# A change to a kernel

A Trainium2 kernel in raw Bass. Each change is traced through the code before it is run; then its result is given, and at the end why.

## The inputs

From the reference program:

~~~python
D_MODEL = 1024
BATCH = 1
SEQ = 256
DEPTH = 1
CHUNK = 64
D_RNN = 1280
H_RNN = 16
RNN_BLOCK = D_RNN // H_RNN
CONV_A = 4
LRU_C = 8.0
H_ATT = 16
HEAD_DIM = 64
D_ATT = H_ATT * HEAD_DIM
Q_BLOCK = 128
D_FF = 3 * D_MODEL
CONV_F = 3
N_BRANCH = 2
D_IN = 2 * D_RNN + 3 * D_ATT + H_ATT + N_BRANCH * D_MODEL
RMS_EPS = 1e-6
DEPTH_2 = 2
N_MIXERS = 2
N_A_LAYERS = (DEPTH_2 + 1) // 2
N_B_LAYERS = DEPTH_2 // 2
HGRN_EXPAND = 128
HGRN_HEADS = D_MODEL // HGRN_EXPAND
HGRN_FDIM = HGRN_HEADS * HGRN_EXPAND
HGRN_IDIM = D_MODEL // HGRN_HEADS
HGRN_CHUNK = 64
ATTN_HEADS = 8
ATTN_HEAD_DIM = D_MODEL // ATTN_HEADS
MOBA_BLOCK = 256
MOBA_TOPK = 3
MOBA_QCHUNK = 32
REL_BUCKETS = 32
REL_MAX_DISTANCE = 1024
D_FF_2 = -(-(8 * D_MODEL) // (3 * 256)) * 256
_drawn_inputs = setup_inputs
def setup_inputs(seed=0):
    out = dict(first_inputs(seed))
    for name, value in second_inputs(seed + 1).items():
        if name != "x":
            out[name + "_2"] = value
    return out
def setup_inputs(seed=0):
    import zlib
    import numpy as np
    out = dict(_drawn_inputs(seed))
    spreads = {}
    factors = {'b_rg_a': 8.0,
     'b_rg_x': 8.0,
     'b_merge': 8.0,
     'conv_f_b': 5.976,
     'norm_mix_2': 6.742,
     'norm_ffn_2': 4.567,
     'hgrn_lb_logits_2': 8.0,
     'hgrn_out_norm_2': 8.0,
     'final_norm_2': 2.832}
    for name, (base, spread) in spreads.items():
        noise = np.random.default_rng([zlib.crc32(name.encode()), seed]).standard_normal(out[name].shape)
        drawn = base * np.exp(spread * noise) if base else spread * noise
        out[name] = __import__('jax').numpy.asarray(drawn.astype(out[name].dtype))
    for name, factor in factors.items():
        out[name] = (out[name] * factor).astype(out[name].dtype)
    return out
~~~

## The kernel

This version passes the check below. Parts that the changes do not touch are left out, as marked.

~~~python
from contextlib import ExitStack
import concourse.bass as bass
from concourse import mybir
F32 = mybir.dt.float32
F32R = mybir.dt.float32r
I32 = mybir.dt.int32
ACT = mybir.ActivationFunctionType
ALU = mybir.AluOpType
AX = mybir.AxisListType
P = 128
S = 256
D = 1024
C = D // P
D_RNN = 1280
R = D_RNN // P
RNN_BLOCK = 80
H_FOX, DH_FOX = 16, 64
H_MOBA, DH_MOBA = 8, 128
BUCKETS = 32
F1 = 3 * D // P
F2 = 2816 // P
EPS = 1e-6
LRU_C = 8.0
NEG = -1.0e30
BLK = 8
RING = 4
BANKS = 4
HI_AHEAD, LO_AHEAD = 4, 3
PHASES = [("xa", R, R), ("v", C, C), ("gates", 8, 0), ("ga", R, R), ("qk", 2 * C, 2 * C), ("sa", C, C), ("sb", C, C),
# ... lines 30 to 33 left out
PART, TILE = {}, {}
# ... lines 35 to 38 left out
PARTS, TILES = _p, _t
GATE_IN = [[0, 1], [0, 1, 2], [1, 2, 3], [2, 3, 4], [3, 4]]
GATE_PARTS = [[0, 1, 2], [3, 4]]
COLS, NCOL = {}, 0
# ... lines 43 to 48 left out
EXT = 3 * P
LEVELS = 8
UNITS = 82
def build(nc, stream, par_d, x_d, wf_d, table_d, onehot_d, ident_d, mask_d, lmask_d, out_d):
    scr = nc.dram_tensor("bias_rows", [H_MOBA, P, EXT], F32, kind="Internal")
    with ExitStack() as ctx:
        def sb(name, shape, dt=F32):
            return ctx.enter_context(nc.sbuf_tensor(name, shape, dt))
        def sem(name):
            return ctx.enter_context(nc.semaphore(name))
# ... lines 59 to 63 left out
        u_hi = sb("u_hi", [P, F1, S], F32R)
        u_lo = sb("u_lo", [P, F1, S], F32R)
        F = sb("work", [P, UNITS, S])
        par = sb("par", [P, NCOL])
        der = sb("derived", [P, 66])
        ident = sb("ident", [P, P])
# ... lines 70 to 75 left out
        ncum = sb("ncum", [H_FOX, S])
        cum_t = sb("cum_t", [P, 2, H_FOX])
        bank = [ctx.enter_context(nc.psum_tensor(f"bank{i}", [P, 512], F32)) for i in range(8)]
        def flat(ap):
            return ap.rearrange("p u t -> p (u t)")
        X = F[:, 52:60, :]
        RSTD = F[:, 81, :]
        SQT, ACC, SQL = F[:, 24, :], F[:, 25, :], F[:, 26, :]
        M = F[:, 12:20, :]
        SQ, HT = F[:, 60:68, :], F[:, 32:40, :]
        ext = flat(F[0:H_MOBA, 60:62, :])[:, 0:EXT]
        onehot = flat(F[0:BUCKETS, 44:46, :])[:, 0:EXT]
        table = F[0:BUCKETS, 46, 0:H_MOBA]
        XA, GA, XC = F[:, 0:10, :], F[:, 0:10, :], F[:, 10:20, :]
        Q, K, V = F[:, 20:28, :], F[:, 28:36, :], F[:, 36:44, :]
        WF_HI, WF_LO = (u[:, 2 * R + 2, 0:C * H_FOX] for u in (u_hi, u_lo))
        CUM_HI, CUM_LO = u_hi[0:H_FOX, 2 * R, :], u_lo[0:H_FOX, 2 * R, :]
        EYE_R = u_hi[0:H_FOX, 2 * R + 1, 0:H_FOX]
        SGA, SGB = F[:, 44:52, :], F[:, 52:60, :]
        RG, IG, ASQ = F[:, 60:70, :], F[:, 70:80, :], F[:, 48:50, :]
        PRA, PRB = F[:, 70:78, :], F[:, 0:8, :]
        UB, YB, GB, PB, GR = F[:, 0:4, :], F[:, 4:8, :], F[:, 8:10, :], F[:, 10:12, :], F[:, 0:2, :]
        FG, CUM, KK, QS = F[:, 0:8, :], F[:, 8:16, :], F[:, 16:24, :], F[:, 24:32, :]
        INP, OG = F[:, 32:40, :], F[:, 40:48, :]
        LM = flat(F[:, 48:52, :]).bitcast(I32).rearrange("p (l t) -> p l t", l=LEVELS)
        EB = [F[:, 0:8, :], F[:, 60:68, :]]
        PD = F[:, 68:76, :].rearrange("p u (z t) -> p (u z) t", z=2)
        PX = F[:, 76:80, :].rearrange("p u (z t) -> p (u z) t", z=2)
        ONES_ROW = F[:, 80, :]
        OC, OH = F[:, 8:16, :], F[:, 16:24, :]
        MQ, MK, MV = F[:, 0:8, :], F[:, 8:16, :], F[:, 32:40, :]
        BIAS = flat(F[:, 68:80, :]).rearrange("p (h e) -> p h e", h=H_MOBA)
        def col(name, c=0):
            return par[:, COLS[name] + c:COLS[name] + c + 1]
        def dcol(name, e):
            return par[:, bass.ds(e + COLS[name], 1)]
        D_SP, D_NSP, D_LB, D_1LB, D_T, D_E, D_EPS = 0, 10, 20, 28, 36, 46, 63
        touch = der[:, 62:63]
        RCOL = der[:, 64:66]
        landed = [sem(f"part_landed{i}") for i in range(RING)]
        hi_ready, lo_ready = sem("hi_ready"), sem("lo_ready")
        part_done, evacuated = sem("part_done"), sem("evacuated")
        x_in = [sem(f"x_half_in{i}") for i in range(2)]
        par_in, wf_in, tab_in, cst_in, x_back, lm_in, bias_in = (
            sem(n) for n in ("par_in", "wf_in", "table_in", "const_in", "x_back", "lmask_in", "bias_in"))
        ext_out, out_done = sem("bias_rows_out"), sem("out_done")
        ones_ready = sem("ones_ready")
        sq_ready, stat_done, rms_ready, rstd_ready = (
            sem(n) for n in ("square_ready", "stat_done", "rms_ready", "rstd_ready"))
        ht_ready, hh_ready, hl_ready, x_ready = sem("h_ready"), sem("h_hi_ready"), sem("h_lo_ready"), sem("x_ready")
        post_t, post_pool = sem("post_scaled"), sem("post_scaled_by_pool")
        ext_mm, ext_ready = sem("bias_rows_made"), sem("bias_rows_ready")
        act_step, dve_step, pool_step = sem("act_step"), sem("dve_step"), sem("pool_step")
        der_ready, sp_ln, lb_exp = sem("derived_ready"), sem("softplus_ln"), sem("lb_exp")
        f_mm, f_ln, cum_ready, cumt_mm, cumt_ready, cum_split = (
            sem(n) for n in ("f_mm", "f_ln", "cum_ready", "cum_t_mm", "cum_t_ready", "cum_split"))
        tap_done, taps_done, xch_ready, xcl_ready = (
            sem(n) for n in ("tap_done", "taps_done", "xc_hi_ready", "xc_lo_ready"))
        gates_evac, ix_done, tanh_done, decay_done, gain_done, root_done, scan_done, ya_done, yah, yal = (
            sem(n) for n in ("gates_evac", "ix_done", "tanh_done", "decay_done", "gain_done", "root_done",
                             "scan_done", "ya_done", "ya_hi_ready", "ya_lo_ready"))
        s_mm, s_evac, mx_done, negmax, exp_done, rsum_done, p_ready, pt_mm, pt_copied, pv_mm, y_hi, y_lo = (
            sem(n) for n in ("scores_mm", "scores_evac", "max_done", "negmax_ready", "exp_done", "rsum_ready",
                             "probs_ready", "probs_t_mm", "probs_t_copied", "pv_mm", "y_hi_ready", "y_lo_ready"))
        merged, mh, ml = sem("merged"), sem("merged_hi"), sem("merged_lo")
        pair_free, gate_ready, uh_ready, ul_ready = (
            sem(n) for n in ("pair_free", "gate_ready", "u_hi_ready", "u_lo_ready"))
        f_ready, k_ready, logf_ready, hcum_ready = sem("f_ready"), sem("k_ready"), sem("logf_ready"), sem("hcum_ready")
# ... lines 144 to 159 left out
        def lin(i, m, c):
            return c if isinstance(i, int) else i * m + c
        class Chain:
            def __init__(self, eng, s):
                self.eng, self.s, self.n = eng, s, 0
            def wait(self, ins):
                ins.then_inc(self.s, 1)
                self.n += 1
                self.eng.wait_ge(self.s, self.n)
        NORMS = {n: i for i, n in enumerate(["mix", "post", "ffn", "post2", "n0", "o", "f0", "n1", "f1", "final"])}
        X_SRC = {"ffn": (x_ready, 0), "n0": (x_ready, C), "f0": (x_ready, 2 * C), "n1": (evacuated, TILE["down1"]),
                 "f1": (evacuated, TILE["mo"]), "final": (evacuated, TILE["down2"])}
        PAIR_SUMS = ["mix", "ffn", "n0"]
        POOL_SUMS = ["post", "post2", "o", "f0", "n1", "f1", "final"]
        LAST_BY_ACT = ["post", "post2", "final"]
        NEXT = {"mix": "mix_pre", "ffn": "ffn_pre", "n0": "norm_mix", "f0": "norm_ffn", "n1": "norm_mix",
                "f1": "norm_ffn"}
        GAIN0 = {"mix": 0, "ffn": 0, "n0": 0, "f0": 0, "n1": C, "f1": C}
        SCANS = {}
        for t in range(R):
            SCANS.setdefault(H_FOX + 5 + (2 * t + 1) // 3, []).append(t)
        H_COUNT = {n: 8 * i for i, n in enumerate(["mix", "ffn", "n0", "f0", "n1", "f1"])}
# ... lines 182 to 190 left out
            def load(i, c):
                sp.wait_ge(lo_ready, lin(i, RING, c) - RING + 1)
                src = (stream[bass.ds(lin(i, RING, c), 1), :, :].rearrange("o p f -> p (o f)")
                       if not isinstance(i, int) else stream[c])
                sp.dma_start(raw[:, c % RING, :], src).then_inc(landed[c % RING], 16)
# ... lines 196 to 201 left out
        def _(act):
            A = nc.scalar.activation
            def hi(i, m, c):
                if isinstance(i, int) and c >= PARTS:
                    return
                slot = c % RING
                act.wait_ge(landed[slot], lin(i, 16 * m // RING, 16 * (c // RING + 1)))
                A(w_hi[:, slot, :], raw[:, slot, :], ACT.Copy).then_inc(hi_ready, 1)
            def multiplied(c, i=0, m=0):
                act.wait_ge(part_done, lin(i, m, c + 1))
            def out_of(t):
                return bank[t % BANKS][:, 0:S]
            def rms(norm, columns=False):
                act.wait_ge(stat_done, NORMS[norm] + 1)
                A(RSTD, bank[4][:, 0:S], ACT.Sqrt, scale=1.0 / D, bias=der[:, D_EPS:D_EPS + 1]).then_inc(rms_ready, 1)
                if columns:
                    A(RCOL, bank[4][:, S:S + 2], ACT.Sqrt, scale=1.0 / D,
                      bias=der[:, D_EPS:D_EPS + 1]).then_inc(col_rms, 1)
            def split(norm, c):
                if norm == "mix":
                    act.wait_ge(x_in[2 * c // C], 16)
                else:
                    act.wait_ge(X_SRC[norm][0], X_SRC[norm][1] + c + 1)
                A(h_hi[:, c, :], X[:, c, :], ACT.Copy, scale=col(NEXT[norm], GAIN0[norm] + c)).then_inc(hh_ready, 1)
                if norm in ("ffn", "n0"):
                    A(SQ[:, c, :], X[:, c, :], ACT.Square).then_inc(sq_ready, 1)
# ... lines 228 to 272 left out
            def logarithms():
                act.wait_ge(act_step, 5)
                A(az, az, ACT.Ln, bias=1.0).then_inc(f_ln, 1)
                A(der[:, D_SP:D_SP + R], e_lam, ACT.Ln, bias=1.0).then_inc(sp_ln, 1)
            lam, e_lam = par[:, COLS["lam"]:COLS["lam"] + R], der[:, D_T:D_T + R]
            z, az = att_s[0:H_FOX, 0, 0:S], att_s[0:H_FOX, 1, 0:S]
            def token_pair(name, n, dst, scale):
                multiplied(PART[name] + n + 1)
                for tok in range(2):
                    src = out_of(TILE[name] + n + tok)
                    A(dst[:, 4 * tok + n // 2, :], src, ACT.Copy, scale=scale[:, tok:tok + 1]).then_inc(evacuated, 1)
                for j in range(2):
                    hi(0, 0, PART[name] + n + j + HI_AHEAD)
# ... lines 286 to 303 left out
            def lru_decay(t):
                act.wait_ge(ix_done, t + 1)
                act.wait_ge(gates_evac, R + t + 1)
                A(XC[:, t, :], RG[:, t, :], ACT.Tanh, scale=der[:, D_SP + t:D_SP + t + 1]).then_inc(tanh_done, 1)
                act.wait_ge(tanh_done, t + 1)
                A(RG[:, t, :], RG[:, t, :], ACT.Exp, scale=der[:, D_NSP + t:D_NSP + t + 1]).then_inc(decay_done, 1)
# ... lines 310 to 314 left out
            def lru_gelu():
                act.wait_ge(ga_normed, R)
                A(GA, GA, ACT.Gelu_apprx_tanh).then_inc(gelu_done, 1)
            def lru_root():
                act.wait_ge(gain_done, R)
                A(XC, XC, ACT.Sqrt).then_inc(root_done, 1)
            def lru_out(t):
                act.wait_ge(ya_done, t + 1)
                A(u_hi[:, R + t, :], GA[:, t, :], ACT.Copy).then_inc(yah, 1)
            def exps(n):
                b = n % 2
                act.wait_ge(negmax, n + 1)
                for j, (a, e) in enumerate([(0, P), (P, EXT)]):
                    A(att_s[:, b, a:e], att_s[:, b, a:e], ACT.Exp, bias=stat_s[:, b, 2 + j:3 + j],
                      accum_out=stat_s[:, b, 4 + j:5 + j]).then_inc(exp_done, 1)
            def copy_pt(n):
                act.wait_ge(pt_mm, n + 1)
                if n >= 2:
                    act.wait_ge(pv_mm, n - 1)
                A(att_pt[:, n % 2, :], bank[6][:, 0:EXT], ACT.Copy).then_inc(pt_copied, 1)
            def head_out(n, t):
                act.wait_ge(pv_mm, n + 1)
                A(u_hi[:, t, :], bank[7][:, 0:S], ACT.Copy).then_inc(y_hi, 1)
            def merge_gate(n):
                act.wait_ge(evacuated, TILE["sa"] + n + 1)
                dst = (SGA if n < C else SGB)[:, n % C, :]
                A(dst, dst, ACT.Sigmoid, bias=col("b_merge", n)).then_inc(sg_ready, 1)
# ... lines 342 to 455 left out
            def feed(name, per, norm):
                for j in range(per * C):
                    multiplied(PART[name] + j)
                    if j < per * C - 1:
                        hi(0, 0, PART[name] + j + HI_AHEAD)
                    if j % per == per - 1:
                        split(norm, j // per)
                hi(0, 0, PART[name] + per * C - 1 + HI_AHEAD)
            def swiglu(name):
                with act.Fori(0, 2 * F2 // 4) as i:
                    A(touch, touch, ACT.Silu)
                    for j in range(4):
                        multiplied(PART[name] + j, i, 4)
                        if j % 2:
                            act.wait_ge(evacuated, lin(i, 4, TILE[name] + j))
                            A(GB[:, j // 2, :], GR[:, j // 2, :], ACT.Silu).then_inc(gate_ready, 1)
                        hi(i, 4, PART[name] + j + HI_AHEAD)
# ... lines 473 to 528 left out
        def _(dve):
            v = nc.vector
            chain = Chain(dve, dve_step)
            def lo(i, m, c):
                if isinstance(i, int) and c >= PARTS:
                    return
                slot = c % RING
                dve.wait_ge(hi_ready, lin(i, m, c + 1))
                v.tensor_tensor(w_lo[:, slot, :], raw[:, slot, :], w_hi[:, slot, :].bitcast(F32),
                                ALU.subtract).then_inc(lo_ready, 1)
            def multiplied(c, i=0, m=0):
                dve.wait_ge(part_done, lin(i, m, c + 1))
            def out_of(t):
                return bank[t % BANKS][:, 0:S]
            def step(name, j):
                lo(0, 0, PART[name] + j + LO_AHEAD)
            def columns(n):
                dve.wait_ge(col_mm, n)
                v.tensor_copy(RCOL, bank[4][:, S:S + 2]).then_inc(col_ready, 1)
            def rstd(norm, with_columns=False):
                dve.wait_ge(rms_ready, NORMS[norm] + 1)
                v.reciprocal(RSTD, RSTD).then_inc(rstd_ready, 1)
                if with_columns:
                    dve.wait_ge(col_rms, 1)
                    v.reciprocal(RCOL, RCOL).then_inc(col_ready, 1)
                dve.wait_ge(rstd_ready, NORMS[norm] + 1)
            def h_low(norm, c):
                dve.wait_ge(hh_ready, H_COUNT[norm] + c + 1)
                v.scalar_tensor_tensor(out=h_lo[:, c, :], in0=X[:, c, :], scalar=col(NEXT[norm], GAIN0[norm] + c),
                                       in1=h_hi[:, c, :].bitcast(F32), op0=ALU.mult,
                                       op1=ALU.subtract).then_inc(hl_ready, 1)
            def normed(dst, t):
                v.tensor_tensor(dst, out_of(t), RSTD, ALU.mult).then_inc(evacuated, 1)
            def add_normed(norm, gain, n0, after):
                rstd(norm)
                def scaled(c):
                    if c % 2 == 0:
                        dve.wait_ge(evacuated, TILE["wo" if norm == "post" else "down"] + c + 1)
                        v.tensor_tensor(M[:, c, :], M[:, c, :], RSTD, ALU.mult).then_inc(post_t, 1)
                scaled(0)
                for c in range(C):
# ... lines 570 to 589 left out
            for r, l in enumerate((l0, l1)):
                v.tensor_tensor(der[:, D_E + C * r:D_E + C * r + C], l, der[:, D_LB:D_LB + C],
                                ALU.subtract).then_inc(der_ready, 1)
            dve.wait_ge(wf_in, 16)
            v.tensor_copy(WF_HI, wf[:, :]).then_inc(wf_split, 1)
            dve.wait_ge(wf_split, 1)
            v.tensor_tensor(WF_LO, wf[:, :], WF_HI.bitcast(F32), ALU.subtract).then_inc(wf_split, 1)
            lo(0, 0, 2)
            step("xa", 0)
            rstd("mix")
            for p in range(R // 2):
# ... lines 601 to 609 left out
                for j in (1, 2, 3):
                    for t in pair:
# ... lines 612 to 615 left out
                        ins = v.scalar_tensor_tensor(out=XC[:, t, j:S], in0=XA[:, t, 0:S - j],
                                                     scalar=col("conv_w", (3 - j) * R + t), in1=XC[:, t, j:S],
                                                     op0=ALU.mult, op1=ALU.add)
                        ins.then_inc(taps_done if j == 3 else tap_step, 1)
            def parameters():
                lam = par[:, COLS["lam"]:COLS["lam"] + R]
# ... lines 622 to 630 left out
                chain.wait(v.tensor_tensor(e1, e0, e1, ALU.add))
                chain.wait(v.reciprocal(e1, e1))
                chain.wait(v.tensor_tensor(der[:, D_LB:D_LB + C], e0, e1, ALU.mult))
                v.tensor_scalar(der[:, D_1LB:D_1LB + C], der[:, D_LB:D_LB + C], -1.0, 1.0, ALU.mult,
                                ALU.add).then_inc(der_ready, 1)
            def forget_sums():
                dve.wait_ge(f_ln, 1)
                z, az = att_s[0:H_FOX, 0, 0:S], att_s[0:H_FOX, 1, 0:S]
                chain.wait(v.tensor_scalar(z, z, 0.0, None, ALU.min))
                chain.wait(v.tensor_tensor(az, az, z, ALU.subtract))
                chain.wait(v.memset(z, 1.0))
                v.tensor_tensor_scan(ncum[:, :], z, az, 0.0, ALU.mult, ALU.add).then_inc(cum_ready, 1)
            for n in range(C):
                step("v", n)
                if n == 0:
                    dve.wait_ge(f_mm, 1)
                    v.tensor_tensor(att_s[0:H_FOX, 0, 0:S], bank[7][0:H_FOX, 0:S], RSTD[0:H_FOX, :],
                                    ALU.mult).then_inc(f_normed, 1)
            for n in range(8):
                step("gates", n)
                if n == 0:
                    forget_sums()
                if n == 4:
                    parameters()
            def lru_gain(t):
                dve.wait_ge(square_done, t + 1)
                v.scalar_tensor_tensor(out=XC[:, t, :], in0=ASQ[:, t % 2, :], scalar=1.0, in1=XC[:, t, :],
                                       op0=ALU.add, op1=ALU.mult).then_inc(gain_done, 1)
            def lru_scan(t):
                dve.wait_ge(b_done, t + 1)
                v.tensor_tensor_scan(XC[:, t, :], RG[:, t, :], IG[:, t, :], 0.0, ALU.mult,
                                     ALU.add).then_inc(scan_done, 1)
            def lru_lo(t):
                dve.wait_ge(yah, t + 1)
                v.tensor_tensor(u_lo[:, R + t, :], GA[:, t, :], u_hi[:, R + t, :].bitcast(F32),
                                ALU.subtract).then_inc(yal, 1)
            def maxima(n):
                b = n % 2
                dve.wait_ge(s_evac, 2 * n + 2)
                for j, (a, e) in enumerate([(0, P), (P, EXT)]):
                    v.tensor_reduce(stat_s[:, b, j:j + 1], att_s[:, b, a:e], AX.X, ALU.max).then_inc(mx_done, 1)
                dve.wait_ge(mx_done, 2 * n + 2)
                v.tensor_scalar(stat_s[:, b, 2:4], stat_s[:, b, 0:2], -1.0, None, ALU.mult).then_inc(negmax, 1)
            def probabilities(n):
                b = n % 2
                dve.wait_ge(exp_done, 2 * n + 2)
                v.reciprocal(stat_s[:, b, 6:8], stat_s[:, b, 4:6]).then_inc(rsum_done, 1)
                dve.wait_ge(rsum_done, n + 1)
                for j, (a, e) in enumerate([(0, P), (P, EXT)]):
                    v.tensor_scalar(att_s[:, b, a:e], att_s[:, b, a:e], stat_s[:, b, 6 + j:7 + j], None,
                                    ALU.mult).then_inc(p_ready, 1)
            def head_low(t, count):
                dve.wait_ge(y_hi, count)
                v.tensor_tensor(u_lo[:, t, :], bank[7][:, 0:S], u_hi[:, t, :].bitcast(F32),
                                ALU.subtract).then_inc(y_lo, 1)
            def fox_shift(n):
                b = n % 2
                dve.wait_ge(s_mm, n + 1)
                if n >= 2:
                    dve.wait_ge(pt_mm, n - 1)
                for j, (a, e) in enumerate([(0, P), (P, EXT)]):
                    v.scalar_tensor_tensor(out=att_s[:, b, a:e], in0=bank[4 + b][:, a:e], scalar=cum_t[:, j, n:n + 1],
                                           in1=mask[:, a:e], op0=ALU.add, op1=ALU.add).then_inc(s_evac, 1)
            dve.wait_ge(cst_in, 32)
            for t in range(R):
                step("ga", t)
                if t >= 1:
                    lru_gain(t - 1)
                if t == 4:
                    dve.wait_ge(cumt_mm, 1)
                    v.tensor_scalar(cum_t[:, :, :], bank[7][:, 0:2 * H_FOX].rearrange("p (b h) -> p b h", b=2), -1.0,
                                    None, ALU.mult).then_inc(cumt_ready, 1)
            dve.wait_ge(cumt_ready, 1)
            dve.wait_ge(evacuated, TILE["qk"])
            for s in range(4 * C):
                step("qk", s)
# ... lines 707 to 709 left out
                    head_low((s - 6) // 2, (s - 6) // 2 + 1)
                for t in SCANS.get(s, []):
                    lru_scan(t)
                for t in SCANS.get(s - 3, []):
                    lru_lo(t)
                multiplied(PART["qk"] + s)
                t = s // 2 % C
                if s >= 2 * C:
                    normed((SGA if s < 3 * C else SGB)[:, s % C, :], TILE["qk"] + s)
                elif s % 2:
                    normed(K[:, t, :], TILE["qk"] + s)
                else:
                    v.scalar_tensor_tensor(out=Q[:, t, :], in0=out_of(TILE["qk"] + s), scalar=DH_FOX ** -0.5, in1=RSTD,
                                           op0=ALU.mult, op1=ALU.mult).then_inc(evacuated, 1)
                if s == 0:
                    lru_gain(R - 1)
                if 0 <= s - 2 < H_FOX:
                    fox_shift(s - 2)
                    maxima(s - 2)
            dve.wait_ge(sg_ready, 2 * C)
            for t in range(C):
                last = (R * t + R - 1) // BLK
                for n in range((R * t - 1) // BLK + 1 if t else 0, last + 1):
                    step("pa", n)
                multiplied(PART["pa"] + last)
                v.tensor_tensor(PRA[:, t, :], out_of(TILE["pa"] + t), SGA[:, t, :], ALU.mult).then_inc(evacuated, 1)
            def merged_low(t):
                dve.wait_ge(mh, t + 1)
                v.tensor_tensor(h_lo[:, t, :], PRA[:, t, :], h_hi[:, t, :].bitcast(F32), ALU.subtract).then_inc(ml, 1)
            for t in range(C):
                step("pb", t)
                if t >= 1:
                    merged_low(t - 1)
                multiplied(PART["pb"] + t)
                v.tensor_tensor(PRB[:, t, :], out_of(TILE["pb"] + t), SGB[:, t, :], ALU.mult).then_inc(evacuated, 1)
                dve.wait_ge(evacuated, TILE["pb"] + t + 1)
                v.tensor_tensor(PRA[:, t, :], PRA[:, t, :], PRB[:, t, :], ALU.add).then_inc(merged, 1)
# ... lines 747 to 750 left out
            add_normed("post", "mix_post", 0, "ffn")
            def up_pair(i, p, first=False):
                pair = (2 * p, 2 * p + 1)
                for j in pair:
# ... lines 755 to 779 left out
            def gate_key(t):
                dve.wait_ge(f_raw, t + 1)
                v.tensor_scalar(FG[:, t, :], FG[:, t, :], der[:, D_1LB + t:D_1LB + t + 1],
                                der[:, D_LB + t:D_LB + t + 1], ALU.mult, ALU.add).then_inc(f_ready, 1)
                dve.wait_ge(f_ready, t + 1)
                v.tensor_scalar(KK[:, t, :], FG[:, t, :], -1.0, 1.0, ALU.mult, ALU.add).then_inc(k_ready, 1)
# ... lines 786 to 805 left out
            def halves(ap, l):
                w = flat(ap).rearrange("p (n b) -> p n b", b=2 ** l)
                return w[:, :, 0:2 ** (l - 1)], w[:, :, 2 ** (l - 1):]
            def level_args(l):
                low, _ = halves(CUM, l)
                elow, _ = halves(EB[l % 2], l)
                n, h = low.shape[1], low.shape[2]
                mid = low[:, :, h - 1:h].to_broadcast([P, n, h])
                if l >= 3:
                    dve.wait_ge(lev_mm, 4 + 2 * (l - 2))
                v.tensor_tensor(elow, mid, low, ALU.subtract).then_inc(arg_ready, 1)
            def level_keys(l):
                klow, _ = halves(KK, l)
                elow, _ = halves(EB[l % 2], l)
                dve.wait_ge(dec_ready, l)
                v.tensor_tensor(elow, elow, klow, ALU.mult).then_inc(x_low, 1)
# ... lines 822 to 855 left out
            for c in range(C + 1):
# ... lines 857 to 861 left out
                if c >= 1:
                    dve.wait_ge(oh_hi, c)
                    v.tensor_tensor(u_lo[:, c - 1, :], OH[:, c - 1, :], u_hi[:, c - 1, :].bitcast(F32),
                                    ALU.subtract).then_inc(oh_lo, 1)
            for t in range(3):
                step("ho", t)
# ... lines 868 to 880 left out
            def add_branch(name, per, norm):
                for j in range(per * C):
                    step(name, j)
                    t = j // per
                    if j % per == 0 and t >= 1 and norm != "final":
                        h_low(norm, t - 1)
                    if j % per == per - 1:
                        multiplied(PART[name] + j)
                        v.tensor_tensor(X[:, t, :], X[:, t, :], out_of(TILE[name] + t), ALU.add).then_inc(evacuated, 1)
                if norm != "final":
                    h_low(norm, C - 1)
            def swiglu(name, norm, pairs0):
                step(name, 0)
                rstd(norm)
                def pair_tile(i, j, first=False):
                    multiplied(PART[name] + j, i, 4)
                    if j % 2 == 0:
                        dve.wait_ge(pair_free, lin(i, 2, pairs0 + j // 2 + 1))
                    normed(YB[:, j, :] if j % 2 else GR[:, j // 2, :], TILE[name] + j)
                    if not first:
                        lo(i, 4, PART[name] + j + LO_AHEAD)
# ... lines 902 to 915 left out
            def moba_shift(h):
                n, b = H_FOX + h, h % 2
                dve.wait_ge(s_mm, n + 1)
                dve.wait_ge(pt_mm, n - 1)
                for j, (a, e) in enumerate([(0, P), (P, EXT)]):
                    v.scalar_tensor_tensor(out=att_s[:, b, a:e], in0=bank[4 + b][:, a:e], scalar=DH_MOBA ** -0.5,
                                           in1=BIAS[:, h, a:e], op0=ALU.mult, op1=ALU.add).then_inc(s_evac, 1)
# ... lines 923 to 946 left out
            for c in range(C):
                if c % 4 != 3:
                    dve.wait_ge(fin_scaled, c + 1)
                    v.tensor_tensor(HT[:, c, :], HT[:, c, :], RSTD, ALU.mult).then_inc(ht_ready, 1)
        @block.gpsimd
        def _(pool):
            g = nc.gpsimd
            chain = Chain(pool, pool_step)
            def pair_sums(norm):
                for c in range(1, C, 2):
                    pool.wait_ge(sq_ready, C * PAIR_SUMS.index(norm) + c + 1)
                    g.tensor_tensor(SQ[:, c, :], SQ[:, c, :], SQ[:, c - 1, :], ALU.add).then_inc(pair_sum, 1)
                    if c == 3:
                        pool.wait_ge(pair_sum, 5 * PAIR_SUMS.index(norm) + 2)
                        g.tensor_tensor(SQ[:, 3, :], SQ[:, 3, :], SQ[:, 1, :], ALU.add).then_inc(pair_sum, 1)
            pool.dma_start(onehot, onehot_d).then_inc(tab_in, 16)
            pool.dma_start(table, table_d).then_inc(tab_in, 16)
            pool.dma_start(wf[:, :], wf_d).then_inc(wf_in, 16)
            pool.dma_start(ident[:, :], ident_d).then_inc(cst_in, 16)
            pool.dma_start(mask[:, :], mask_d).then_inc(cst_in, 16)
            g.memset(ONES_ROW, 1.0).then_inc(one_row, 1)
            pair_sums("mix")
            for t in range(R):
                pool.wait_ge(xch_ready, t + 1)
                g.tensor_tensor(u_lo[:, t, :], XC[:, t, :], u_hi[:, t, :].bitcast(F32),
                                ALU.subtract).then_inc(xcl_ready, 1)
            pool.wait_ge(ext_ready, 1)
            pool.dma_start(bass.AP(tensor=scr, offset=0, ap=[[P * EXT, H_MOBA], [EXT, P], [1, EXT]]),
                           ext.rearrange("h (o e) -> h o e", o=1).to_broadcast([H_MOBA, P, EXT])).then_inc(ext_out, 16)
            pool.wait_ge(cst_in, 32)
            g.tensor_copy(EYE_R, ident[0:H_FOX, 0:H_FOX]).then_inc(cum_split, 1)
            pool.wait_ge(cum_ready, 1)
            g.tensor_copy(CUM_HI, ncum[:, :]).then_inc(cum_split, 1)
            pool.wait_ge(cum_split, 2)
            g.tensor_tensor(CUM_LO, ncum[:, :], CUM_HI.bitcast(F32), ALU.subtract).then_inc(cum_split, 1)
            for t in range(R):
                pool.wait_ge(gates_evac, t + 1)
                pool.wait_ge(xcl_ready, R)
                g.tensor_tensor(IG[:, t, :], IG[:, t, :], XC[:, t, :], ALU.mult).then_inc(ix_done, 1)
            for t in range(R):
                pool.wait_ge(decay_done, t + 1)
                if t >= 2:
                    pool.wait_ge(gain_done, t - 1)
                g.tensor_tensor(ASQ[:, t % 2, :], RG[:, t, :], RG[:, t, :], ALU.mult).then_inc(square_done, 1)
                pool.wait_ge(evacuated, TILE["ga"] + t + 1)
                g.tensor_tensor(GA[:, t, :], GA[:, t, :], RSTD, ALU.mult).then_inc(ga_normed, 1)
            pool.wait_ge(root_done, 1)
            for t in range(R + 2):
# ... lines 995 to 1007 left out
            def squares(norm, src, count, n0):
                N = C - 1 if norm in LAST_BY_ACT else C
                for c in range(N):
# ... lines 1011 to 1013 left out
                    else:
                        chain.wait(g.tensor_tensor(SQT, src[:, c, :], src[:, c, :], ALU.mult))
                        ins = g.tensor_tensor(ACC, ACC, SQT, ALU.add)
                        if c < N - 1:
                            chain.wait(ins)
                        else:
                            ins.then_inc(acc_ready, 1)
            def half_scaled(norm):
                pool.wait_ge(rstd_ready, NORMS[norm] + 1)
                for c in range(1, C, 2):
                    g.tensor_tensor(M[:, c, :], M[:, c, :], RSTD, ALU.mult).then_inc(post_pool, 1)
            def products(i, pair, pairs0, tiles_ready, t0):
                pool.wait_ge(gate_ready, lin(i, 2, pairs0 + pair + 1))
                pool.wait_ge(tiles_ready, lin(i, 4, t0 + 2 * pair + 2))
                g.tensor_tensor(PB[:, pair, :], GB[:, pair, :], YB[:, 2 * pair + 1, :], ALU.mult).then_inc(pair_free, 1)
                pool.wait_ge(pair_free, lin(i, 2, 2 + pairs0 + pair + 1))
                dst_h, dst_l = u_hi[:, bass.ds(i * 2 + pair, 1), :], u_lo[:, bass.ds(i * 2 + pair, 1), :]
                g.tensor_copy(dst_h, PB[:, pair:pair + 1, :]).then_inc(uh_ready, 1)
                pool.wait_ge(uh_ready, lin(i, 2, pairs0 + pair + 1))
                g.tensor_tensor(dst_l, PB[:, pair:pair + 1, :], dst_h.bitcast(F32), ALU.subtract).then_inc(ul_ready, 1)
            def swiglu(name, pairs0):
                with pool.Fori(0, F2 // 2) as i:
                    for pair in range(2):
                        products(i, pair, pairs0, evacuated, TILE[name])
# ... lines 1038 to 1046 left out
            def halves(ap, l):
                w = flat(ap).rearrange("p (n b) -> p n b", b=2 ** l)
                return w[:, :, 0:2 ** (l - 1)], w[:, :, 2 ** (l - 1):]
            def level_args(l):
                low, up = halves(CUM, l)
                n, h = low.shape[1], low.shape[2]
                if l >= 3:
                    pool.wait_ge(lev_mm, 4 + 2 * (l - 2))
                g.tensor_tensor(halves(EB[l % 2], l)[1], up, low[:, :, h - 1:h].to_broadcast([P, n, h]),
                                ALU.subtract).then_inc(arg_up, 1)
            pool.wait_ge(hcum_ready, C)
            level_args(1)
# ... lines 1059 to 1077 left out
            for c in range(3, C, 4):
                g.tensor_tensor(HT[:, c, :], HT[:, c, :], RSTD, ALU.mult).then_inc(ht_pool, 1)
        @block.tensor
        def _(pe):
            mm = nc.tensor.matmul
            def three(out, slot, b, r_hi, r_lo, start, stop):
                s = slice(b * P, (b + 1) * P)
                mm(out, w_hi[:, slot, s], r_hi, start=start, stop=False)
                mm(out, w_hi[:, slot, s], r_lo, start=False, stop=False)
                return mm(out, w_lo[:, slot, s], r_hi, start=False, stop=stop)
            def free_bank(i, m, t):
                if t >= BANKS or not isinstance(i, int):
                    pe.wait_ge(evacuated, lin(i, m, t - BANKS + 1))
            def tile(i, c, t, x_hi=h_hi, x_lo=h_lo, low=None, n0=0, blocks=range(BLK)):
                if blocks[0] == 0:
                    pe.wait_ge(lo_ready, lin(i, 4, c + 1))
                    free_bank(i, 4, t)
                for b in blocks:
                    if low is not None:
                        pe.wait_ge(low, n0 + b + 1)
                    last = three(bank[t % BANKS][:, 0:S], c % RING, b, x_hi[:, b, :], x_lo[:, b, :], b == 0,
                                 b == BLK - 1)
                if blocks[-1] == BLK - 1:
                    last.then_inc(part_done, 1)
            def tiles(c, t, n, x_hi=h_hi, x_lo=h_lo):
                with pe.Fori(0, n // 4) as i:
                    for j in range(4):
                        tile(i, c + j, t + j, x_hi, x_lo)
            def stat(norm, columns=False):
                pe.wait_ge(acc_ready, POOL_SUMS.index(norm) + 1)
                last = mm(bank[4][:, 0:S], ones[:, :], ACC, start=True, stop=norm not in LAST_BY_ACT)
                if norm in LAST_BY_ACT:
                    pe.wait_ge(last_sq, LAST_BY_ACT.index(norm) + 1)
                    last = mm(bank[4][:, 0:S], ones[:, :], SQL, start=False, stop=True)
                if columns:
                    for tok in range(2):
                        last = mm(bank[4][:, S + tok:S + tok + 1], ACC[:, tok * P:(tok + 1) * P], ones[:, 0:1],
                                  start=True, stop=True)
                last.then_inc(stat_done, 1)
            def keep_clock(n):
                for _ in range(n):
                    mm(bank[5][:, S:S + P], ones[:, :], ones[:, :], start=True, stop=True)
            def pair_stat(norm):
                for n, b in ((3, 3), (4, 5), (5, 7)):
                    pe.wait_ge(pair_sum, 5 * PAIR_SUMS.index(norm) + n)
                    last = mm(bank[4][:, 0:S], ones[:, :], SQ[:, b, :], start=(b == 3), stop=(b == C - 1))
                last.then_inc(stat_done, 1)
            def columns(norm):
                pe.wait_ge(rstd_ready, NORMS[norm] + 1)
                for tok in range(2):
                    last = mm(bank[4][:, S + tok:S + tok + 1], RSTD[0:1, tok * P:(tok + 1) * P], ones[0:1, 0:1],
                              start=True, stop=True)
                last.then_inc(col_mm, 1)
            def after_norm(norm, name, n):
# ... lines 1132 to 1134 left out
                for b in range(BLK):
                    pe.wait_ge(hl_ready, H_COUNT[norm] + b + 1)
                    for j in range(2):
                        last = three(bank[(t + j) % BANKS][:, 0:S], (c + j) % RING, b, h_hi[:, b, :], h_lo[:, b, :],
# ... lines 1139 to 1182 left out
            pe.wait_ge(tab_in, 32)
            mm(bank[5][0:H_MOBA, 0:EXT], table, onehot, start=True, stop=True).then_inc(ext_mm, 1)
            for t in range(2, R):
                if t == 6:
# ... lines 1187 to 1189 left out
            for c in range(C):
# ... lines 1191 to 1193 left out
                last = mm(out, WF_LO[:, ws], h_hi[:, c, :], start=False, stop=(c == C - 1))
            last.then_inc(f_mm, 1)
            for n in range(0, C, 2):
                for tok in range(2):
# ... lines 1198 to 1200 left out
            for n in range(8):
# ... lines 1202 to 1212 left out
                last.then_inc(part_done, 1)
            pe.wait_ge(cst_in, 32)
            pe.wait_ge(cum_ready, 1)
            for b in range(2):
                last = nc.tensor.transpose(bank[7][:, b * H_FOX:(b + 1) * H_FOX], ncum[:, b * P:(b + 1) * P],
                                           ident[0:H_FOX, 0:H_FOX])
            last.then_inc(cumt_mm, 1)
            tiles(PART["ga"], TILE["ga"], 8)
            for t in range(8, R):
                tile(0, PART["ga"] + t, TILE["ga"] + t)
            def transposes(n):
                b = n % 2
                pe.wait_ge(p_ready, 2 * n + 2)
                if n >= 1:
                    pe.wait_ge(pt_copied, n)
                for j in range(3):
                    ks = slice(j * P, (j + 1) * P)
                    last = nc.tensor.transpose(bank[6][:, ks], att_s[:, b, ks], ident[:, :])
                last.then_inc(pt_mm, 1)
            def fox_scores(h):
                t, o, out = h // 2, h % 2 * DH_FOX, bank[4 + h % 2]
                pe.wait_ge(evacuated, TILE["qk"] + 2 * t + 2)
                if h >= 2:
                    pe.wait_ge(s_evac, 2 * h - 2)
                sel = EYE_R[:, h:h + 1].to_broadcast([H_FOX, P])
                for a, e, qb in ((0, P, 0), (P, EXT, 1)):
                    mm(out[:, a:e], Q[o:o + DH_FOX, t, qb * P:(qb + 1) * P], K[o:o + DH_FOX, t, 0:e - a],
                       start=True, stop=False)
                    mm(out[:, a:e], sel, CUM_HI[:, 0:e - a], start=False, stop=False)
                    last = mm(out[:, a:e], sel, CUM_LO[:, 0:e - a], start=False, stop=True)
                last.then_inc(s_mm, 1)
            def values(n, out, vt):
                pe.wait_ge(pt_copied, n + 1)
                pt = att_pt[:, n % 2, :]
                mm(out[:, 0:P], vt(0), pt[:, 0:P], start=True, stop=True)
                mm(out[:, P:S], vt(0), pt[:, P:2 * P], start=True, stop=False)
                mm(out[:, P:S], vt(1), pt[:, 2 * P:EXT], start=False, stop=True).then_inc(pv_mm, 1)
            def fox_values(h):
                if h >= 2 and h % 2 == 0:
                    pe.wait_ge(y_lo, h // 2)
                o = h % 2 * DH_FOX
                values(h, bank[7][o:o + DH_FOX, 0:S],
                       lambda kb: flat(V[:, 4 * kb:4 * kb + 4, :])[:, h * DH_FOX:(h + 1) * DH_FOX])
            pe.wait_ge(gates_evac, 2 * R)
            pe.wait_ge(cumt_ready, 1)
            pe.wait_ge(cum_split, 3)
            for s in range(3 * C):
                tile(0, PART["qk"] + s, TILE["qk"] + s)
                if 0 <= s - 4 < H_FOX:
                    transposes(s - 4)
                if 0 <= s - 2 < H_FOX:
                    fox_scores(s - 2)
                if 0 <= s - 5 < H_FOX:
                    fox_values(s - 5)
            tiles(PART["sb"], TILE["sb"], C)
            for t in range(C):
                for k in range(R):
                    n, b = divmod(R * t + k, BLK)
# ... lines 1271 to 1306 left out
            def diagonal_mm():
                for g in range(4):
                    for j in range(4):
                        c, tok = (4 * g + j) // 2, slice(j % 2 * P, (j % 2 + 1) * P)
                        last = mm(bank[4 + g][:, j * P:(j + 1) * P], KK[:, c, tok], QS[:, c, tok], start=True,
                                  stop=True)
                    last.then_inc(lev_mm, 1)
            def across_mm():
                for g in range(2):
                    pe.wait_ge(lev_sel, 4 + 2 * (LEVELS - 3) + g + 1)
                    for j in range(4):
                        c = 4 * g + j
                        last = mm(bank[4 + g][:, j * P:(j + 1) * P], EB[0][:, c, 0:P], EB[0][:, c, P:S], start=True,
                                  stop=True)
                    last.then_inc(lev_mm, 1)
# ... lines 1322 to 1343 left out
            for c in range(C):
# ... lines 1345 to 1347 left out
                def it(tok):
                    return flat(INP[:, 4 * tok:4 * tok + 4, :])[:, c * P:(c + 1) * P]
                mm(out[:, 0:P], it(0), PD[:, 2 * c, :], start=True, stop=True)
                mm(out[:, P:S], it(0), PX[:, c, :], start=True, stop=False)
                mm(out[:, P:S], it(1), PD[:, 2 * c + 1, :], start=False, stop=True).then_inc(o_mm, 1)
            tile(0, PART["ho"], TILE["ho"], u_hi, u_lo, low=oh_lo)
            for t in (1, 2):
# ... lines 1355 to 1365 left out
            def moba_scores(h):
                out = bank[4 + h % 2]
                pe.wait_ge(evacuated, TILE["mqk"] + 2 * h + 2)
                pe.wait_ge(s_evac, 2 * (H_FOX + h) - 2)
                mm(out[:, 0:P], MQ[:, h, 0:P], MK[:, h, 0:P], start=True, stop=True)
                mm(out[:, P:EXT], MQ[:, h, P:S], MK[:, h, :], start=True, stop=True).then_inc(s_mm, 1)
            def moba_values(h):
                pe.wait_ge(y_lo, C + h)
                values(H_FOX + h, bank[7][:, 0:S], lambda kb: flat(MV[:, 4 * kb:4 * kb + 4, :])[:, h * P:(h + 1) * P])
# ... lines 1375 to 1385 left out
            def first(t, blocks):
                tile(0, PART["mo"] + t, TILE["mo"] + t, u_hi, u_lo, y_lo, C, blocks)
# ... lines 1388 to 1402 left out
def bucket_of(dist):
    import math
    import numpy as np
    exact = BUCKETS // 2
    n = np.maximum(dist, 0)
    nf = np.maximum(n, exact).astype(np.float32)
    large = exact + (np.log(nf / np.float32(exact)) / np.float32(math.log(1024 / exact))
                     * np.float32(BUCKETS - exact)).astype(np.int32)
    return np.where(n < exact, n, np.minimum(large, BUCKETS - 1))
def kernel(**inputs):
# ... lines 1413 to 1416 left out
    def parts_of(w):
        k, n = w.shape
        per = -(-k // (BLK * P))
        out = np.zeros((n // P, per, P, BLK, P), np.float32)
        for j in range(per):
            rows = w[j * BLK * P:(j + 1) * BLK * P]
            kb = rows.shape[0] // P
            out[:, j, :, :kb, :] = rows.reshape(kb, P, n // P, P).transpose(2, 1, 0, 3)
        return out.reshape(-1, P, BLK * P)
    def packed(w):
        k, n = w.shape
        b = w.reshape(k // P, P, n // P, P).transpose(2, 0, 1, 3).reshape(-1, BLK, P, P)
        return b.transpose(0, 2, 1, 3).reshape(-1, P, BLK * P)
    def gate_parts(w):
        out = np.zeros((2, 2, P, BLK, P), np.float32)
        for g in range(2):
            dense = np.zeros((5 * P, 5 * P), np.float32)
            for h in range(8):
                s = slice(h * RNN_BLOCK, (h + 1) * RNN_BLOCK)
                dense[s, s] = w[8 * g + h]
            for n, tiles in enumerate(GATE_PARTS):
                blocks = [(f, o) for o in tiles for f in GATE_IN[o]]
                for b, (f, o) in enumerate(blocks):
                    out[g, n, :, b, :] = dense[f * P:(f + 1) * P, o * P:(o + 1) * P]
        return out.reshape(4, P, BLK * P)
    def paired(w):
        k, n = w.shape
        return w.reshape(k, 2, n // (2 * P), P).transpose(0, 2, 1, 3).reshape(k, n)
# ... lines 1445 to 1459 left out
    def cols(x):
        return x.reshape(-1, P).T
# ... lines 1462 to 1474 left out
    ident = np.eye(P, dtype=np.float32)
# ... lines 1476 to 1484 left out
    aps = [nc.dram_tensor("in_" + n, x.shape, mybir.dt.from_np(x.dtype), kind="ExternalInput").ap()
           for n, x in arrays.items()]
    out = nc.dram_tensor("out", (P, C, S), F32, kind="ExternalOutput").ap()
# ... lines 1488 to 1492 left out
~~~

## The check

Each version is built for the chip and then run in the instruction-level simulator with its race detector on. The run must end, and the outputs must be finite and agree with the reference within bounds. A version can fail by a data race, a semaphore race, a deadlock, NaN or inf, wrong values, a read of memory that it has not written, or a refusal by the build. The simulator fills memory that was never written with NaN and refuses most reads of bytes that still belong to an earlier tile. The race detector takes semaphore waits and drains, with what follows from them, as order. Queue order serves between TensorE's matmuls and transposes, except in the row-tile case below; on another engine it does not order a compute instruction's write after an earlier compute instruction's read, whatever the distance. It also counts as data races, when nothing orders them, two engines on one PSUM bank and 32-partition quadrant, reads included; two matmuls from different row tiles of one tiling mode into one bank and quadrant; and two Pool instructions in which different Q7 cores both read or both write the same 16 partitions, the cores being counted from each operand's start partition. A wait on an engine's compute instruction covers its earlier compute instructions. Most reads of SBUF or PSUM bytes last written under another tensor's name are refused, padding included.

## Change 1, to the kernel above

~~~diff
--- before.py
+++ after.py
@@ -87,10 +87,11 @@
         onehot = flat(F[0:BUCKETS, 44:46, :])[:, 0:EXT]
         table = F[0:BUCKETS, 46, 0:H_MOBA]
         XA, GA, XC = F[:, 0:10, :], F[:, 0:10, :], F[:, 10:20, :]
-        Q, K, V = F[:, 20:28, :], F[:, 28:36, :], F[:, 36:44, :]
+        QZ = [F[:, 20:28, :], F[:, 52:60, :]]
+        K, V = F[:, 28:36, :], F[:, 36:44, :]
         WF_HI, WF_LO = (u[:, 2 * R + 2, 0:C * H_FOX] for u in (u_hi, u_lo))
-        CUM_HI, CUM_LO = u_hi[0:H_FOX, 2 * R, :], u_lo[0:H_FOX, 2 * R, :]
-        EYE_R = u_hi[0:H_FOX, 2 * R + 1, 0:H_FOX]
+        CUM_TWO, EYE_R = u_hi[:, 2 * R, :], u_hi[:, 2 * R + 1, 0:H_FOX]
+        CUM_HI, CUM_LO = u_hi[0:H_FOX, 2 * R, :], u_hi[32:32 + H_FOX, 2 * R, :]
         SGA, SGB = F[:, 44:52, :], F[:, 52:60, :]
         RG, IG, ASQ = F[:, 60:70, :], F[:, 70:80, :], F[:, 48:50, :]
         PRA, PRB = F[:, 70:78, :], F[:, 0:8, :]
@@ -127,8 +128,9 @@
         ext_mm, ext_ready = sem("bias_rows_made"), sem("bias_rows_ready")
         act_step, dve_step, pool_step = sem("act_step"), sem("dve_step"), sem("pool_step")
         der_ready, sp_ln, lb_exp = sem("derived_ready"), sem("softplus_ln"), sem("lb_exp")
-        f_mm, f_ln, cum_ready, cumt_mm, cumt_ready, cum_split = (
-            sem(n) for n in ("f_mm", "f_ln", "cum_ready", "cum_t_mm", "cum_t_ready", "cum_split"))
+        f_mm, f_ln, cum_ready, cumt_mm, cumt_ready, cum_split, cum_zero, cum_eye, qz_zero = (
+            sem(n) for n in ("f_mm", "f_ln", "cum_ready", "cum_t_mm", "cum_t_ready", "cum_split", "cum_zeroed", "head_rows",
+                             "queries_zeroed"))
         tap_done, taps_done, xch_ready, xcl_ready = (
             sem(n) for n in ("tap_done", "taps_done", "xc_hi_ready", "xc_lo_ready"))
         gates_evac, ix_done, tanh_done, decay_done, gain_done, root_done, scan_done, ya_done, yah, yal = (
@@ -640,6 +642,11 @@
                 chain.wait(v.tensor_tensor(az, az, z, ALU.subtract))
                 chain.wait(v.memset(z, 1.0))
                 v.tensor_tensor_scan(ncum[:, :], z, az, 0.0, ALU.mult, ALU.add).then_inc(cum_ready, 1)
+                dve.wait_ge(cum_zero, 2)
+                dve.wait_ge(cum_ready, 1)
+                v.tensor_copy(CUM_HI, ncum[:, :]).then_inc(cum_split, 1)
+                dve.wait_ge(cum_split, 1)
+                v.tensor_tensor(CUM_LO, ncum[:, :], CUM_HI.bitcast(F32), ALU.subtract).then_inc(cum_split, 1)
             for n in range(C):
                 step("v", n)
                 if n == 0:
@@ -719,8 +726,12 @@
                 elif s % 2:
                     normed(K[:, t, :], TILE["qk"] + s)
                 else:
-                    v.scalar_tensor_tensor(out=Q[:, t, :], in0=out_of(TILE["qk"] + s), scalar=DH_FOX ** -0.5, in1=RSTD,
-                                           op0=ALU.mult, op1=ALU.mult).then_inc(evacuated, 1)
+                    for o in (0, DH_FOX):
+                        rows = slice(o, o + DH_FOX)
+                        ins = v.scalar_tensor_tensor(out=QZ[o // DH_FOX][rows, t, :], in0=out_of(TILE["qk"] + s)[rows, :],
+                                                     scalar=DH_FOX ** -0.5, in1=RSTD[rows, :], op0=ALU.mult,
+                                                     op1=ALU.mult)
+                    ins.then_inc(evacuated, 1)
                 if s == 0:
                     lru_gain(R - 1)
                 if 0 <= s - 2 < H_FOX:
@@ -965,6 +976,8 @@
             pool.dma_start(ident[:, :], ident_d).then_inc(cst_in, 16)
             pool.dma_start(mask[:, :], mask_d).then_inc(cst_in, 16)
             g.memset(ONES_ROW, 1.0).then_inc(one_row, 1)
+            g.memset(CUM_TWO.bitcast(F32), 0.0).then_inc(cum_zero, 1)
+            g.memset(EYE_R.bitcast(F32), 0.0).then_inc(cum_zero, 1)
             pair_sums("mix")
             for t in range(R):
                 pool.wait_ge(xch_ready, t + 1)
@@ -974,11 +987,13 @@
             pool.dma_start(bass.AP(tensor=scr, offset=0, ap=[[P * EXT, H_MOBA], [EXT, P], [1, EXT]]),
                            ext.rearrange("h (o e) -> h o e", o=1).to_broadcast([H_MOBA, P, EXT])).then_inc(ext_out, 16)
             pool.wait_ge(cst_in, 32)
-            g.tensor_copy(EYE_R, ident[0:H_FOX, 0:H_FOX]).then_inc(cum_split, 1)
-            pool.wait_ge(cum_ready, 1)
-            g.tensor_copy(CUM_HI, ncum[:, :]).then_inc(cum_split, 1)
-            pool.wait_ge(cum_split, 2)
-            g.tensor_tensor(CUM_LO, ncum[:, :], CUM_HI.bitcast(F32), ALU.subtract).then_inc(cum_split, 1)
+            pool.wait_ge(cum_zero, 2)
+            for o in (0, 32):
+                g.tensor_copy(EYE_R[o:o + H_FOX, :], ident[o:o + H_FOX, o:o + H_FOX]).then_inc(cum_eye, 1)
+            pool.wait_ge(hh_ready, C)
+            pool.wait_ge(hl_ready, C)
+            for o, q in ((0, QZ[1]), (DH_FOX, QZ[0])):
+                g.memset(q[o:o + DH_FOX, :, :], 0.0).then_inc(qz_zero, 1)
             for t in range(R):
                 pool.wait_ge(gates_evac, t + 1)
                 pool.wait_ge(xcl_ready, R)
@@ -1230,16 +1245,14 @@
                     last = nc.tensor.transpose(bank[6][:, ks], att_s[:, b, ks], ident[:, :])
                 last.then_inc(pt_mm, 1)
             def fox_scores(h):
-                t, o, out = h // 2, h % 2 * DH_FOX, bank[4 + h % 2]
+                t, out = h // 2, bank[4 + h % 2]
                 pe.wait_ge(evacuated, TILE["qk"] + 2 * t + 2)
                 if h >= 2:
                     pe.wait_ge(s_evac, 2 * h - 2)
-                sel = EYE_R[:, h:h + 1].to_broadcast([H_FOX, P])
+                sel = EYE_R[:, h:h + 1].to_broadcast([P, P])
                 for a, e, qb in ((0, P, 0), (P, EXT, 1)):
-                    mm(out[:, a:e], Q[o:o + DH_FOX, t, qb * P:(qb + 1) * P], K[o:o + DH_FOX, t, 0:e - a],
-                       start=True, stop=False)
-                    mm(out[:, a:e], sel, CUM_HI[:, 0:e - a], start=False, stop=False)
-                    last = mm(out[:, a:e], sel, CUM_LO[:, 0:e - a], start=False, stop=True)
+                    mm(out[:, a:e], QZ[h % 2][:, t, qb * P:(qb + 1) * P], K[:, t, 0:e - a], start=True, stop=False)
+                    last = mm(out[:, a:e], sel, CUM_TWO[:, 0:e - a], start=False, stop=True)
                 last.then_inc(s_mm, 1)
             def values(n, out, vt):
                 pe.wait_ge(pt_copied, n + 1)
@@ -1255,7 +1268,9 @@
                        lambda kb: flat(V[:, 4 * kb:4 * kb + 4, :])[:, h * DH_FOX:(h + 1) * DH_FOX])
             pe.wait_ge(gates_evac, 2 * R)
             pe.wait_ge(cumt_ready, 1)
-            pe.wait_ge(cum_split, 3)
+            pe.wait_ge(cum_split, 2)
+            pe.wait_ge(cum_eye, 2)
+            pe.wait_ge(qz_zero, 2)
             for s in range(3 * C):
                 tile(0, PART["qk"] + s, TILE["qk"] + s)
                 if 0 <= s - 4 < H_FOX:
~~~

### Trace

1. The hunks, in order.
- Views: `Q` becomes `QZ[0] = F[:, 20:28]` and `QZ[1] = F[:, 52:60]`, the bytes of `X` and `SGB`. `CUM_TWO = u_hi[:, 20]` and `EYE_R = u_hi[:, 21, 0:16]` span 128 partitions. `CUM_LO` moves to `u_hi[32:48, 20]`.
- Semaphores: `cum_zero`, `cum_eye`, `qz_zero` are new.
- `forget_sums`: DVE writes `CUM_HI` and `CUM_LO`; `cum_split` reaches 2.
- Query evacuation: two DVE instructions of 64 partitions, one `evacuated` increment.
- Pool start: memsets of `CUM_TWO` and `EYE_R` through `bitcast(F32)`.
- Pool middle: two `EYE_R` copies and two `QZ` memsets replace the split; the waits on `cum_ready` and `cum_split` go.
- `fox_scores`: two matmuls per block, each contracting over 128 partitions, into banks 4 and 5.
- PE waits: `cum_split` 2, `cum_eye` 2, `qz_zero` 2.

2. Do the values agree? The copy for `o = 32` takes `ident[32:48, 32:48]`, so column h of `EYE_R` holds 1 at rows h and 32+h and 0 elsewhere. Against `CUM_TWO` (hi in rows 0:16, lo in rows 32:48, zeros elsewhere) this gives hi+lo of head h. For h = 0, `QZ[0][:, 0]` has queries in rows 0:64 and zeros in 64:128. For h = 15, `QZ[1][:, 7]` has zeros in 0:64 and queries in 64:128. `K[:, t]` is written on all 128 rows by `normed`, so the zeros multiply finite numbers. Each block opens with `start=True` and closes before the next opens. The arithmetic is unchanged.

3. Is every newly read byte written first? `CUM_TWO`: Pool memset, then `dve.wait_ge(cum_zero, 2)`, the two DVE writes, then `pe.wait_ge(cum_split, 2)`. `EYE_R`: memset, `pool.wait_ge(cum_zero, 2)`, copies, `pe.wait_ge(cum_eye, 2)`. `QZ` zero halves: `pe.wait_ge(qz_zero, 2)`. Data halves: `pe.wait_ge(evacuated, TILE["qk"] + 2 * t + 2)`, which is 2 past the base for t = 0 and 16 for t = 7; the increment sits on the second instruction and covers the first. All are views of `u_hi` or `work`, so the tensor names match.

4. Can the counts be met two ways, or never? `cum_zero`, `cum_eye` and `qz_zero` each get two increments and are awaited only at 2. `cum_split` gets 1, DVE waits for 1, then 2. The zeroing memsets precede every Pool wait, so DVE cannot stall on them. `hh_ready` and `hl_ready` reach 8 with the "mix" norm (`H_COUNT["mix"] = 0`), which needs only `split` and `h_low`. No cycle forms. The dropped `pool.wait_ge(cum_ready, 1)` guarded the `ncum` reads, and `dve.wait_ge(cum_ready, 1)` now guards them.

5. Does `QZ[1]` overwrite `X` too early? Readers of `X` are ACT's `h_hi` copy, DVE's `h_low` and the squares. The memset follows `pool.wait_ge(hh_ready, C)` and `pool.wait_ge(hl_ready, C)`. `pair_sums("mix")` has already waited for `sq_ready` up to 0 + 7 + 1 = 8. The lines that square `X` for "mix" are left out. The DVE half is written after `multiplied(PART["qk"] + s)`, and PE waited for `hl_ready` earlier. The printed readers are ordered.

6. Does `SGB` overwrite `QZ[1]` while PE reads it? The last read is `fox_scores(15)` at s = 17. The first `SGB` write is at s = 24, after `multiplied(PART["qk"] + 24)`, an increment on a later matmul; a wait on an engine's compute instruction covers its earlier compute instructions. This closes.

7. Are the operands legal? The `CUM_LO` subtraction reads `ncum` and `CUM_HI`, both starting at partition 0, and writes from partition 32. The Trainium skill, page "VectorE: DVE Perf Modes", places the compiler's refusal and the hang on SBUF inputs with different starts; a changed output quadrant only holds the instruction. The evacuation has one PSUM input and one SBUF input on equal rows, 0:64 or 64:128. Pool touches SBUF only. Whether the build accepts an fp32 memset of bytes that a float32r matmul reads, the Trainium skill does not say; this stays open and is given no weight in the verdict.

8. Pool neighbours. The check counts two Pool instructions in which different Q7 cores both read or both write the same 16 partitions, cores counted from each operand's start partition. The Pool stream now runs:
- a: ten `u_lo[:, t, :]` subtractions, start 0; core 2 writes partitions 32–47 and core 4 writes 64–79.
- b: `EYE_R[0:16]` copy; core 0 on 0–15.
- c: `EYE_R[32:48]` copy; start 32, so core 0 reads and writes 32–47.
- d: memset `QZ[1][0:64]`; start 0, so core 2 writes 32–47.
- e: memset `QZ[0][64:128]`; start 64, so core 0 writes 64–79.
- f: `g.tensor_tensor(IG[:, t, :], ...)`; start 0, core 4 writes 64–79, core 2 writes 32–47.
The removed block used only operands starting at partition 0, so c and e are the first printed Pool operands with a shifted start.

9. Is c ordered before d? Between them stand `pool.wait_ge(hh_ready, C)` and `pool.wait_ge(hl_ready, C)`. Those increments come from ACT and DVE, and neither engine waits on `cum_eye`; only PE does, just before the "qk" loop, long after "mix". Pool never waits on `cum_eye`. The Trainium skill, page "GPSIMD Engine Reference", warns that consecutive Pool instructions are no barrier between cores. Core 0 in c and core 2 in d write partitions 32–47 with nothing ordering them, on every schedule.

10. Is e ordered before f? The loop waits for `gates_evac` t+1 and `xcl_ready` R. The second covers a, which is earlier than e. `gates_evac` follows the gate matmuls, which PE issues before its `qz_zero` wait. So core 0 in e and core 4 in f are unordered on partitions 64–79 for t = 0.

11. Is a ordered before c? The printed waits are `ext_ready`, `cst_in` and `cum_zero`; `xcl_ready` is awaited only after e. The increment of `ext_ready` is left out, so this pair is possible, not certain. The two early memsets start at partition 0 like their neighbours, so each partition group keeps its core.

12. Weighing. Values, initialisation, counts and the reuse of `X` and `SGB` close. The pairs c/d and e/f touch different bytes, yet the rule as stated goes by partitions and counts read pairs too, so disjoint bytes do not clear them. They are certain from printed lines; a/c would come slightly earlier if `ext_ready` does not order it, with the same class. A refusal over the float32r memsets would precede the run but rests on nothing printed. The forecast is a data race among the Pool instructions at the `EYE_R[32:48]` copy.

Verdict before the run: it fails with a data race (chance of passing: 20 in 100).

### Result

The version failed with a data race.

~~~text
RaceCondition: Serialization hazard (Pool instruction with Q7 core 2 reading SBUF partitions 32-47 then Pool instruction with Q7 core 0 reading SBUF partitions 32-47): the earlier instruction is Pool instruction #28 and engine Pool is only synchronized with Pool instructions through #18 when the current instruction issues; two Q7 cores both reading, or both writing, the same 16 SBUF partitions at the same time can corrupt data and hang the Pool engine (seen on trn2 hardware). Make the Pool engine wait for the earlier instruction's completion before it issues the current one.
Earlier instruction:
I-3719 :  PL TensorTensor wait:S[xc_hi_ready]>=10 out=[dt.float32r@u_lo_set+2304:[[6144, 128], [1, 256]]] in=[dt.float32@work_set+4864:[[20992, 128], [1, 256]], dt.float32@u_hi_set+2304:[[6144, 128], [1, 256]]] op=AluOpType.subtract  update:S[xc_lo_ready]++1
Current instruction:
I-3725 :  PL TensorCopy out=[dt.float32r@u_hi_set+201984:[[6144, 16], [1, 16]]] in=[dt.float32@ident_set+4128:[[128, 16], [1, 16]]]  update:S[head_rows]++1
~~~

## Trying a fix

Step 11 found it: I-3719 is pair a's last subtraction (`xc_hi_ready` >= 10), core 2; I-3725 is copy c, core 0, both reading partitions 32–47. Pool must wait for `xcl_ready` R there, and for `cum_eye` and `qz_zero` at steps 9 and 10's pairs, keeping the layout.

~~~diff
--- before.py
+++ after.py
@@ -989,10 +989,13 @@
             pool.wait_ge(cst_in, 32)
             pool.wait_ge(cum_zero, 2)
+            pool.wait_ge(xcl_ready, R)
             for o in (0, 32):
                 g.tensor_copy(EYE_R[o:o + H_FOX, :], ident[o:o + H_FOX, o:o + H_FOX]).then_inc(cum_eye, 1)
+            pool.wait_ge(cum_eye, 2)
             pool.wait_ge(hh_ready, C)
             pool.wait_ge(hl_ready, C)
             for o, q in ((0, QZ[1]), (DH_FOX, QZ[0])):
                 g.memset(q[o:o + DH_FOX, :, :], 0.0).then_inc(qz_zero, 1)
+            pool.wait_ge(qz_zero, 2)
             for t in range(R):
                 pool.wait_ge(gates_evac, t + 1)
~~~

The three waits count completions of Pool instructions already issued: ten subtractions, two copies, two memsets. They therefore add no cycle, and order a before c, c before d, and e before the `IG` products. No values or space change. The remaining risk is a fault behind the first one, chiefly a left-out reader of `X` or a left-out use of units 20 to 27 when Pool zeroes `QZ`. The printed readers are ordered, so passing is likely. Chance of passing: 83 in 100.

The patched version passed the check.

The run confirms the three waits together; the patched version was not run on a chip. The patch cures the fault and keeps the new layout. It gives up overlap on Pool: copies no longer run beside the last subtraction, memsets beside the copies, nor the first `IG` product beside the memsets. The `cum_eye` and `qz_zero` waits were not tested alone. The loop's own `xcl_ready` wait is now redundant. No other printed place needs mending.

## Why change 1 failed

The check's own rule decides the case: two Pool instructions may not have different Q7 cores both reading, or both writing, the same 16 partitions unless waits or a drain order the later one after the earlier one's completion, with cores counted from each operand's start partition.

In the kernel before the change, the subtractions were safe because the Pool copies after them started at partition 0, so each partition group kept its core.

The message says that such a pair can corrupt data and hang the Pool engine, as seen on trn2 hardware.

The trace in hindsight. Step 8 decided it by finding the start-32 copy counted as core 0. Step 11 named the reported pair but left it possible, because the `ext_ready` increment is left out; the message shows that wait does not cover the last subtraction, and reports the read side. Step 5 rested partly on left-out squaring lines. Step 7's doubt is settled: the build accepted the fp32 memsets. The pairs of steps 9 and 10 were not reached, as the failing run stopped earlier; the patched version orders both by waits on `cum_eye` and `qz_zero`.

To carry over. When a change makes operands of Pool instructions start at different partitions, count the cores of each operand from its own start. For every two Pool instructions in which different cores both read, or both write, the same 16 partitions, check that waits or a drain order the later one after the earlier one's completion, directly or through another engine, even where the bytes differ.
